# A change to a kernel

A Trainium2 kernel in Tile. Each change is traced through the code before it is run; then its result is given, and at the end why.

## The inputs

From the reference program:

~~~python
D_MODEL = 2048
BATCH = 1
SEQ = 256
DEPTH = 1
CHUNK = 64
N_META = 16
D_MIX = D_MODEL
D_POOL = D_MIX // 2
POOL_WINDOWS = (2, 4, 8, 16)
N_POOL_GROUPS = len(POOL_WINDOWS)
POOL_GROUP = D_POOL // N_POOL_GROUPS
D_ATT = D_MIX - D_POOL
HEAD_DIM = 128
N_HEADS = D_ATT // HEAD_DIM
D_IN = D_POOL + 3 * D_ATT + N_HEADS
D_FF = ((8 * D_MODEL // 3 + 255) // 256) * 256
Q_BLOCK = 128
EPS = 1e-6
kernel_name = "hymba_pool_fox_macaron_block"
_drawn_inputs = setup_inputs
def setup_inputs(seed: int = 0) -> dict:
    key = jax.random.key(seed)
    ks = jax.random.split(key, 20)
    f32 = jnp.float32
    def nrm(k, shape, s):
        return jax.random.normal(k, shape, f32) * s
    def gain(k, shape):
        return 1.0 + 0.05 * jax.random.normal(k, shape, f32)
    return {
        "x": jax.random.normal(ks[0], (BATCH, SEQ, D_MODEL), f32),
        "meta_tokens": nrm(ks[1], (N_META, D_MODEL), 1.0),
        "ffn1_norm": gain(ks[2], (DEPTH, D_MODEL)),
        "ffn1_w_gate": nrm(ks[3], (DEPTH, D_MODEL, D_FF), D_MODEL ** -0.5),
        "ffn1_w_up": nrm(ks[4], (DEPTH, D_MODEL, D_FF), D_MODEL ** -0.5),
        "ffn1_w_down": nrm(ks[5], (DEPTH, D_FF, D_MODEL), D_FF ** -0.5),
        "mix_norm": gain(ks[6], (DEPTH, D_MODEL)),
        "w_in": nrm(ks[7], (DEPTH, D_MODEL, D_IN), D_MODEL ** -0.5),
        "b_forget": jax.random.uniform(ks[8], (DEPTH, N_HEADS), f32, minval=1.0, maxval=5.0),
        "q_norm": gain(ks[9], (DEPTH, HEAD_DIM)),
        "k_norm": gain(ks[10], (DEPTH, HEAD_DIM)),
        "pool_w": nrm(ks[11], (DEPTH, N_POOL_GROUPS, POOL_GROUP, POOL_GROUP), POOL_GROUP ** -0.5),
        "pool_scale": 1.0 + 0.1 * jax.random.normal(ks[12], (DEPTH, D_POOL), f32),
        "w_out": nrm(ks[13], (DEPTH, D_MIX, D_MODEL), D_MIX ** -0.5),
        "ffn2_norm": gain(ks[14], (DEPTH, D_MODEL)),
        "ffn2_w_gate": nrm(ks[15], (DEPTH, D_MODEL, D_FF), D_MODEL ** -0.5),
        "ffn2_w_up": nrm(ks[16], (DEPTH, D_MODEL, D_FF), D_MODEL ** -0.5),
        "ffn2_w_down": nrm(ks[17], (DEPTH, D_FF, D_MODEL), D_FF ** -0.5),
    }
def setup_inputs(seed=0):
    import zlib
    import numpy as np
    out = dict(_drawn_inputs(seed))
    spreads = {}
    factors = {'q_norm': 6.121, 'k_norm': 6.045, 'ffn2_norm': 3.357}
    for name, (base, spread) in spreads.items():
        noise = np.random.default_rng([zlib.crc32(name.encode()), seed]).standard_normal(out[name].shape)
        drawn = base * np.exp(spread * noise) if base else spread * noise
        out[name] = __import__('jax').numpy.asarray(drawn.astype(out[name].dtype))
    for name, factor in factors.items():
        out[name] = (out[name] * factor).astype(out[name].dtype)
    return out
~~~

## The kernel

This version passes the check below.

~~~python
from contextlib import ExitStack
import concourse.bass as bass
import concourse.tile as tile
from concourse import mybir
from concourse._compat import with_exitstack
from concourse.masks import make_causal_mask, make_identity
F32 = mybir.dt.float32
F32R = mybir.dt.float32r
BF16 = mybir.dt.bfloat16
AF = mybir.ActivationFunctionType
ALU = mybir.AluOpType
P = 128
D = 2048
ND = D // P
FF = 5632
NF = FF // P
META = 16
SEQ = 256
L = META + SEQ
NH = 8
EPS = 1e-6
HALF = 8
THIRDS = ((0, 16), (16, 32), (32, 44))
WINDOWS = (2, 4, 8, 16)
G1, GM, G2, GQ, GK, PSC, BF = 0, 16, 32, 48, 49, 50, 58
NPAR = 64
@with_exitstack
def hymba_block(ctx: ExitStack, tc: tile.TileContext, t, out: bass.AP):
    nc = tc.nc
    const = ctx.enter_context(tc.tile_pool(name="const", bufs=1))
    rawp = ctx.enter_context(tc.tile_pool(name="rawp", bufs=7))
    hip = ctx.enter_context(tc.tile_pool(name="hip", bufs=4))
    lop = ctx.enter_context(tc.tile_pool(name="lop", bufs=4))
    actp = ctx.enter_context(tc.tile_pool(name="actp", bufs=1))
    tmp = ctx.enter_context(tc.tile_pool(name="tmp", bufs=2))
    tmp1 = ctx.enter_context(tc.tile_pool(name="tmp1", bufs=1))
    psa = ctx.enter_context(tc.tile_pool(name="psa", bufs=4, space=bass.MemoryType.PSUM))
    psb = ctx.enter_context(tc.tile_pool(name="psb", bufs=4, space=bass.MemoryType.PSUM))
    def ps_a(name):
        return psa.tile([P, 512], F32, tag="a", name=name)
    def ps_b(name):
        return psb.tile([P, 512], F32, tag="b", name=name)
    par = const.tile([P, NPAR], F32, tag="par", name="par")
    nc.scalar.dma_start(out=par, in_=t["par"])
    ones = const.tile([P, P], F32, tag="ones", name="ones")
    nc.vector.memset(ones, 1.0)
    ident = const.tile([P, P], F32, tag="ident", name="ident")
    make_identity(nc, ident)
    identb = const.tile([P, P], BF16, tag="identb", name="identb")
    make_identity(nc, identb)
    maskb = const.tile([P, P], BF16, tag="maskb", name="maskb")
    make_causal_mask(nc, maskb, mask_val=-1e30)
    nc.scalar.preload_act_table_set("natural_log_exp_and_others")
    h = []
    for q4 in range(4):
        hq = const.tile([P, 4, L], F32, tag=f"h{q4}", name=f"h{q4}")
        for k0 in (0, 2):
            nc.scalar.dma_start(
                out=hq[:, k0 : k0 + 2, :], in_=t["h0"][:, 4 * q4 + k0 : 4 * q4 + k0 + 2, :]
            )
        h += [hq[:, i, :] for i in range(4)]
    def split(src, n, tag, scale=None, name=""):
        hi = actp.tile([P, L], F32R, tag=f"{tag}h", name=f"{name}h")
        lo = actp.tile([P, L], F32R, tag=f"{tag}l", name=f"{name}l")
        if scale is None:
            nc.scalar.copy(hi[:, :n], src)
            nc.vector.tensor_tensor(
                out=lo[:, :n], in0=src, in1=hi[:, :n].bitcast(F32), op=ALU.subtract
            )
        else:
            nc.scalar.activation(hi[:, :n], src, AF.Copy, scale=scale)
            nc.vector.scalar_tensor_tensor(
                out=lo[:, :n], in0=src, scalar=scale, in1=hi[:, :n].bitcast(F32),
                op0=ALU.mult, op1=ALU.subtract,
            )
        return hi[:, :n], lo[:, :n]
    class Norm:
        def __init__(self, name, off):
            self.name, self.off, self.n, self.acc = name, off, L - off, None
            self.R = tmp1.tile([P, L], F32, tag="R", name=f"R_{name}")[:, : self.n]
        def add(self, i):
            sq = tmp.tile([P, L], F32, tag="sq", name=f"sq_{self.name}{i}")[:, : self.n]
            if self.acc is None:
                self.acc = tmp1.tile([P, L], F32, tag="acc", name=f"acc_{self.name}")[:, : self.n]
                nc.scalar.activation(self.acc, h[i][:, self.off :], AF.Square)
            else:
                nc.scalar.activation(sq, h[i][:, self.off :], AF.Square)
                nc.vector.tensor_add(self.acc, self.acc, sq)
        def finish(self):
            ps = ps_b(f"ps_{self.name}")[:, : self.n]
            nc.tensor.matmul(ps, ones, self.acc, start=True, stop=True)
            v = tmp1.tile([P, L], F32, tag="nv", name=f"v_{self.name}")[:, : self.n]
            nc.vector.tensor_scalar(v, ps, 1.0 / D, EPS, op0=ALU.mult, op1=ALU.add)
            rsqrt(self.R, v, self.n, self.name)
    def rsqrt(out_, v, n, name):
        y = tmp1.tile([P, 2 * L], F32, tag="ry", name=f"ry_{name}")[:, :n]
        s = tmp1.tile([P, 2 * L], F32, tag="rs", name=f"rs_{name}")[:, :n]
        nc.scalar.activation(y, v, AF.Ln)
        nc.scalar.activation(y, y, AF.Exp, scale=-0.5)
        nc.vector.tensor_mul(s, y, y)
        nc.vector.scalar_tensor_tensor(out=s, in0=s, scalar=-0.5, in1=v, op0=ALU.mult, op1=ALU.mult)
        nc.vector.scalar_tensor_tensor(out=out_, in0=s, scalar=1.5, in1=y, op0=ALU.add, op1=ALU.mult)
    items = []
    def W(src, nk, fn):
        items.append(("w", src, nk, fn))
    def C(fn):
        items.append(("c", None, 0, fn))
    def mm3(ps, whl, x, k, first, last):
        wh, wl = whl[0][:, k, :], whl[1][:, k, :]
        nc.tensor.matmul(ps, wh, x[0], start=first, stop=False)
        nc.tensor.matmul(ps, wh, x[1], start=False, stop=False)
        nc.tensor.matmul(ps, wl, x[0], start=False, stop=last)
    def run(items):
        DMA_AHEAD, SPLIT_AHEAD = 6, 2
        ws = [i for i, it in enumerate(items) if it[0] == "w"]
        raws, splits = {}, {}
        st = {"d": 0, "s": 0}
        def do_dma():
            n = st["d"]
            _, src, nk, _ = items[ws[n]]
            raw = rawp.tile([P, HALF, P], F32, tag="raw", name=f"raw{n}")[:, :nk, :]
            nc.sync.dma_start(out=raw, in_=src)
            raws[n] = raw
            st["d"] += 1
        def do_split():
            n = st["s"]
            nk = items[ws[n]][2]
            raw = raws.pop(n)
            hi = hip.tile([P, HALF, P], F32R, tag="hi", name=f"hi{n}")[:, :nk, :]
            lo = lop.tile([P, HALF, P], F32R, tag="lo", name=f"lo{n}")[:, :nk, :]
            nc.scalar.copy(hi, raw)
            nc.vector.tensor_tensor(out=lo, in0=raw, in1=hi.bitcast(F32), op=ALU.subtract)
            splits[n] = (hi, lo)
            st["s"] += 1
        n = 0
        for kind, _, _, fn in items:
            if kind == "c":
                fn()
                continue
            while st["d"] < min(n + 1 + DMA_AHEAD, len(ws)):
                do_dma()
            while st["s"] < min(n + 1 + (SPLIT_AHEAD if n > 8 else 1), len(ws)):
                do_split()
            fn(splits.pop(n))
            n += 1
    def ffn(name, wgu, wd, x, norm, off, after):
        T = L - off
        g = {}
        def gate_up(j):
            first = name == "f1" and j == 0
            units = ((0, 2), (2, 4), (4, 8), (8, 12), (12, 16)) if first else ((0, 8), (8, 16))
            pss = {}
            def start():
                pss[0] = ps_a(f"{name}g{j}")[:, :T]
                pss[1] = ps_b(f"{name}u{j}")[:, :T]
            C(start)
            for lo_, hi_ in units:
                if first:
                    for k in range(lo_, hi_):
                        C(lambda k=k: prep1(k))
                for w in range(2):
                    if name == "f1" and j == 1:
                        for k in range(2 * lo_ // 2 + 4 * w, 2 * lo_ // 2 + 4 * w + 4):
                            C(lambda k=k: norm.add(k))
                    def mul(whl, w=w, lo_=lo_, hi_=hi_):
                        for k in range(lo_, hi_):
                            mm3(pss[w], whl, x[k], k - lo_, k == 0, k == ND - 1)
                    hf = lo_ // HALF
                    W(wgu[j, w, hf, :, lo_ - hf * HALF : hi_ - hf * HALF, :], hi_ - lo_, mul)
            def evac():
                a = tmp.tile([P, L], F32, tag="ea", name=f"{name}a{j}")[:, :T]
                b = tmp.tile([P, L], F32, tag="eb", name=f"{name}b{j}")[:, :T]
                nc.vector.tensor_mul(a, pss[0], norm.R)
                nc.scalar.activation(a, a, AF.Silu)
                nc.vector.tensor_mul(b, pss[1], norm.R)
                nc.vector.tensor_mul(b, b, a)
                g[j] = split(b, T, f"g{j % 16}", name=f"{name}s{j}")
            return evac
        def down(d, third):
            f0, f1 = THIRDS[third]
            pss = {}
            for s in range(f0, f1, HALF):
                nk = min(HALF, f1 - s)
                def mul(whl, s=s, nk=nk):
                    if s == f0:
                        pss[0] = ps_a(f"{name}d{third}_{d}")[:, :T]
                    for k in range(s, s + nk):
                        mm3(pss[0], whl, g[k], k - s, k == f0, k == f1 - 1)
                W(wd[s // HALF, d, :, :nk, :], nk, mul)
            def evac():
                nc.vector.scalar_tensor_tensor(
                    out=h[d][:, off:], in0=pss[0], scalar=0.5, in1=h[d][:, off:],
                    op0=ALU.mult, op1=ALU.add,
                )
                if third == len(THIRDS) - 1:
                    after(d)
            C(evac)
        held = None
        held_j = 1 if name == "f1" else 0
        for third, (f0, f1) in enumerate(THIRDS):
            for j in range(f0, f1):
                evac = gate_up(j)
                if j == 0 and name == "f1":
                    held = evac
                    continue
                if j == held_j:
                    C(norm.finish)
                if held is not None:
                    C(held)
                    held = None
                C(evac)
            for d in range(ND):
                down(d, third)
    x1 = {}
    norm1 = Norm("n1", 0)
    def prep1(k):
        x1[k] = split(h[k], L, f"x{k}", scale=par[:, G1 + k : G1 + k + 1], name=f"x1_{k}")
    x2 = {}
    nm = {}
    def after1(d):
        if d == 0:
            nm["mix"] = Norm("nm", 0)
        nm["mix"].add(d)
        x2[d] = split(h[d], L, f"x{d}", scale=par[:, GM + d : GM + d + 1], name=f"x2_{d}")
    ffn("f1", t["wgu1"], t["wd1"], x1, norm1, 0, after1)
    cu = {}
    heads = [dict() for _ in range(NH)]
    mix = {}
    def in_tile(j, evac):
        pss = {}
        for hf in range(2):
            def mul(whl, hf=hf):
                if hf == 0:
                    pss[0] = ps_a(f"z{j}")[:, :L]
                for k in range(HALF):
                    kk = hf * HALF + k
                    mm3(pss[0], whl, x2[kk], k, kk == 0, kk == ND - 1)
            W(t["win"][j, hf], HALF, mul)
        C(lambda: evac(pss[0]))
    def forget(ps):
        R = nm["mix"].R
        x, e, d, p = (tmp1.tile([NH, L], F32, tag=f"f_{n}", name=f"f_{n}") for n in "xedp")
        nc.vector.tensor_mul(x, ps[:NH, :], R[:NH, :])
        nc.vector.tensor_scalar_add(x, x, par[:NH, BF : BF + 1])
        nc.scalar.activation(e, x, AF.Abs)
        nc.scalar.activation(e, e, AF.Exp, scale=-1.0)
        nc.vector.tensor_scalar_add(d, e, 2.0)
        nc.vector.reciprocal(d, d)
        nc.vector.tensor_mul(e, e, d)
        nc.vector.tensor_mul(d, e, e)
        nc.vector.tensor_scalar_mul(p, d, 1.0 / 17)
        for c in (15, 13, 11, 9, 7, 5, 3):
            nc.vector.scalar_tensor_tensor(
                out=p, in0=p, scalar=1.0 / c, in1=d, op0=ALU.add, op1=ALU.mult
            )
        nc.vector.scalar_tensor_tensor(out=p, in0=p, scalar=1.0, in1=e, op0=ALU.add, op1=ALU.mult)
        nc.vector.tensor_scalar_min(x, x, 0.0)
        nc.vector.scalar_tensor_tensor(out=x, in0=p, scalar=-2.0, in1=x, op0=ALU.mult, op1=ALU.add)
        nc.vector.memset(p, 1.0)
        nc.vector.tensor_tensor_scan(
            out=d, data0=p, data1=x, initial=0.0, op0=ALU.mult, op1=ALU.add
        )
        nc.vector.tensor_scalar_mul(e, d, -1.0)
        cu["q"] = tmp1.tile([P, 2, L], F32, tag="cuq", name="cuq")
        cu["k"] = tmp1.tile([P, 2, L], F32, tag="cuk", name="cuk")
        nc.vector.memset(cu["q"], 1.0)
        nc.vector.memset(cu["k"], 1.0)
        for hd in range(NH):
            r, pl = 32 * (hd % 4), hd // 4
            nc.gpsimd.dma_start(out=cu["q"][r + 1 : r + 2, pl, :], in_=d[hd : hd + 1, :])
            nc.gpsimd.dma_start(out=cu["k"][r : r + 1, pl, :], in_=e[hd : hd + 1, :])
    def evac_kqv(hd, what):
        def f(ps):
            H = heads[hd]
            R = nm["mix"].R
            o = META if what == "q" else 0
            z = tmp.tile([P, L], F32, tag=f"z{what}", name=f"z{what}{hd}")[:, o:]
            nc.vector.tensor_mul(z, ps[:, o:], R[:, o:])
            H[what] = z
            if what != "v":
                if "sq" not in H:
                    H["sq"] = tmp.tile([P, L + SEQ], F32, tag="sqkq", name=f"sqkq{hd}", bufs=1)
                part = slice(0, L) if what == "k" else slice(L, L + SEQ)
                nc.scalar.activation(H["sq"][:, part], z, AF.Square)
        return f
    gqs = const.tile([P, 1], F32, tag="gqs", name="gqs")
    nc.vector.tensor_scalar_mul(gqs, par[:, GQ : GQ + 1], 1.0 / (P ** 0.5))
    def st_norm(hd):
        H = heads[hd]
        n = L + SEQ
        v = tmp1.tile([P, 2 * L], F32, tag="nvkq", name=f"nvkq{hd}")[:, :n]
        for part in (slice(0, L), slice(L, n)):
            m = part.stop - part.start
            ps = ps_b(f"nkq{hd}_{part.start}")[:, :m]
            nc.tensor.matmul(ps, ones, H["sq"][:, part], start=True, stop=True)
            nc.vector.tensor_scalar(v[:, part], ps, 1.0 / P, EPS, op0=ALU.mult, op1=ALU.add)
        r = tmp1.tile([P, 2 * L], F32, tag="rkq", name=f"rkq{hd}")[:, :n]
        rsqrt(r, v, n, f"kq{hd}")
        for what, part, g in (("k", slice(0, L), par[:, GK : GK + 1]), ("q", slice(L, n), gqs)):
            nc.vector.scalar_tensor_tensor(
                out=H[what], in0=H[what], scalar=g, in1=r[:, part], op0=ALU.mult, op1=ALU.mult
            )
    KB = ((0, META), (META, P + META), (P + META, L))
    def st_vt(hd):
        H = heads[hd]
        ps = ps_b(f"vt{hd}")
        vt = tmp.tile([P, 3, P], F32, tag="vt", name=f"vt{hd}")
        for b, (k0, k1) in enumerate(KB):
            if b == 0:
                nc.tensor.matmul(ps[:META, :P], H["v"][:, k0:k1], ident, start=True, stop=True)
            else:
                nc.tensor.transpose(ps[:, b * P : b * P + P], H["v"][:, k0:k1], ident)
        nc.scalar.copy(vt[:META, 0, :], ps[:META, :P])
        nc.scalar.copy(vt[:, 1:3, :], ps[:, P : 3 * P].rearrange("p (b d) -> p b d", d=P))
        H["vt"] = vt
    QB = ((0, P, P + META, 0), (P, 2 * P, L, P + META))
    SW = P + META + L
    def st_qk(hd):
        H = heads[hd]
        ps = ps_b(f"s{hd}")
        for q0, q1, nk, s0 in QB:
            o = ps[:, s0 : s0 + nk]
            nc.tensor.matmul(o, H["q"][:, q0:q1], H["k"][:, :nk], start=True, stop=False)
            r, pl = 32 * (hd % 4), hd // 4
            nc.tensor.matmul(
                o, cu["q"][r : r + 2, pl, META + q0 : META + q1], cu["k"][r : r + 2, pl, :nk],
                start=False, stop=False,
            )
            nc.tensor.matmul(o[:, nk - P :], identb, maskb, start=False, stop=True)
        pr = tmp.tile([P, SW], F32, tag="pr", name=f"pr{hd}")
        st = tmp.tile([P, 8], F32, tag="st", name=f"st{hd}")
        for b, (q0, q1, nk, s0) in enumerate(QB):
            o = ps[:, s0 : s0 + nk]
            mx, sm = st[:, b : b + 1], st[:, 2 + b : 3 + b]
            nc.vector.tensor_reduce(out=mx, in_=o, axis=mybir.AxisListType.X, op=ALU.max, negate=True)
            nc.scalar.activation(pr[:, s0 : s0 + nk], o, AF.Exp, bias=mx, accum_out=sm)
        nc.vector.reciprocal(st[:, 4:6], st[:, 2:4])
        for b, (q0, q1, nk, s0) in enumerate(QB):
            nc.vector.tensor_scalar_mul(
                pr[:, s0 : s0 + nk], pr[:, s0 : s0 + nk], st[:, 4 + b : 5 + b]
            )
        H["pr"] = pr
    def st_pt(hd):
        H = heads[hd]
        pr = H["pr"]
        ps1, ps0 = ps_b(f"pt1_{hd}"), ps_b(f"pt0_{hd}")
        a, b = QB[0][3], QB[1][3]
        nc.tensor.matmul(ps0[:META, 0:P], pr[:, a : a + META], ident, start=True, stop=True)
        nc.tensor.matmul(ps0[:META, P : 2 * P], pr[:, b : b + META], ident, start=True, stop=True)
        nc.tensor.transpose(ps1[:, 0:P], pr[:, a + META : a + META + P], ident)
        nc.tensor.transpose(ps1[:, P : 2 * P], pr[:, b + META : b + META + P], ident)
        nc.tensor.transpose(ps1[:, 2 * P : 3 * P], pr[:, b + META + P : b + L], ident)
        pt0 = tmp.tile([META, 2 * P], F32, tag="pt0", name=f"pt0s_{hd}")
        pt1 = tmp.tile([P, 3 * P], F32, tag="pt1", name=f"pt1s_{hd}")
        nc.scalar.copy(pt0, ps0[:META, : 2 * P])
        nc.vector.tensor_copy(pt1, ps1[:, : 3 * P])
        H["pt"] = (pt0, pt1)
    def st_pv(hd):
        H = heads[hd]
        pt0, pt1 = H["pt"]
        vt = H["vt"]
        ps = ps_b(f"o{hd}")[:, :SEQ]
        nc.tensor.matmul(ps, vt[:META, 0, :], pt0, start=True, stop=False)
        nc.tensor.matmul(ps, vt[:, 1, :], pt1[:, : 2 * P], start=False, stop=False)
        nc.tensor.matmul(ps[:, P:], vt[:, 2, :], pt1[:, 2 * P :], start=False, stop=True)
        mix[NH + hd] = split(ps, SEQ, f"g{NH + hd}", name=f"mix{NH + hd}")
    pooled = {}
    def evac_pool(c):
        def f(ps):
            R = nm["mix"].R
            p0 = tmp.tile([P, L], F32, tag="pz", name=f"pz{c}")
            nc.vector.tensor_mul(p0, ps, R)
            w = WINDOWS[c // 2]
            s, step = p0, 1
            while step < w:
                s2 = tmp.tile([P, L], F32, tag="pw", name=f"pw{c}_{step}")
                a = 2 * step - 1
                nc.vector.tensor_add(s2[:, a:], s[:, a:], s[:, a - step : L - step])
                s, step = s2, 2 * step
            m = tmp.tile([P, SEQ], F32, tag="pm", name=f"pm{c}")
            nc.vector.scalar_tensor_tensor(
                out=m, in0=s[:, META:], scalar=1.0 / w, in1=p0[:, META:], op0=ALU.mult, op1=ALU.subtract
            )
            pooled[c] = split(m, SEQ, f"pl{c % 4}", name=f"pl{c}")
        return f
    def pool_mix(half):
        def mul(whl):
            for gi in range(2):
                gr = 2 * half + gi
                for dt in range(2):
                    ps = ps_b(f"pmx{gr}_{dt}")[:, :SEQ]
                    for ct in range(2):
                        mm3(ps, whl, pooled[2 * gr + ct], gi * 4 + ct * 2 + dt, ct == 0, ct == 1)
                    d = 2 * gr + dt
                    mix[d] = split(ps, SEQ, f"g{d}", scale=par[:, PSC + d : PSC + d + 1], name=f"mix{d}")
        return mul
    at = {}
    def later(slot, fn, *a):
        at.setdefault(slot, []).append(lambda: fn(*a))
    for hd in range(NH):
        b = 3 * hd + 3
        later(b, st_norm, hd)
        later(b + 1, st_vt, hd)
        later(b + 2, st_qk, hd)
        later(b + 4, st_pt, hd)
        later(b + 5, st_pv, hd)
    slot = 0
    order = [(32, forget)]
    for hd in range(NH):
        order += [(16 + hd, evac_kqv(hd, "k")), (8 + hd, evac_kqv(hd, "q")), (24 + hd, evac_kqv(hd, "v"))]
    order += [(c, evac_pool(c)) for c in range(6)]
    tail = [(c, evac_pool(c)) for c in (6, 7)]
    for n, (j, ev) in enumerate(order):
        in_tile(j, (lambda ps, ev=ev, n=n: (nm["mix"].finish() if n == 0 else None, ev(ps))))
        for fn in at.get(n, ()):
            C(fn)
    W(t["pw"][0], HALF, pool_mix(0))
    for j, ev in tail:
        in_tile(j, ev)
    for s in sorted(at):
        if s >= len(order):
            for fn in at[s]:
                C(fn)
    x3 = {}
    wps = {}
    def out_half(d, hf):
        def mul(whl):
            if hf == 0:
                wps[d] = ps_a(f"wo{d}")[:, :SEQ]
            for k in range(HALF):
                src = mix[NH + k] if hf == 0 else mix[k]
                mm3(wps[d], whl, src, k, hf == 0 and k == 0, hf == 1 and k == HALF - 1)
        W(t["wout"][d, hf], HALF, mul)
    def out_evac(d):
        def f():
            nc.vector.tensor_add(h[d][:, META:], wps[d], h[d][:, META:])
            if d == 0:
                nm["f2"] = Norm("n2", META)
            nm["f2"].add(d)
            x3[d] = split(
                h[d][:, META:], SEQ, f"x{d}", scale=par[:, G2 + d : G2 + d + 1], name=f"x3_{d}"
            )
        C(f)
    out_half(0, 0)
    W(t["pw"][1], HALF, pool_mix(1))
    out_half(1, 0)
    out_half(0, 1)
    out_evac(0)
    out_half(1, 1)
    out_evac(1)
    for d in range(2, ND):
        out_half(d, 0)
        out_half(d, 1)
        out_evac(d)
    class Late:
        @property
        def R(self):
            return nm["f2"].R
        def finish(self):
            nm["f2"].finish()
    def after2(d):
        nc.scalar.dma_start(out=out[d], in_=h[d][:, META:])
    ffn("f2", t["wgu2"], t["wd2"], x3, Late(), META, after2)
    run(items)
def _tiles(w):
    k, n = w.shape
    return w.reshape(k // P // HALF, HALF, P, n // P, P).transpose(3, 0, 2, 1, 4)
def kernel(**inputs):
    import numpy as np
    import concourse.bacc as bacc
    from concourse.bass_utils import run_bass_kernel_spmd
    f = {k: np.asarray(v) for k, v in inputs.items()}
    arrays = {}
    h0 = np.concatenate([f["meta_tokens"], f["x"][0]], axis=0)
    arrays["h0"] = h0.T.reshape(ND, P, L).transpose(1, 0, 2)
    for i, n in ((1, "ffn1"), (2, "ffn2")):
        gu = [_tiles(f[f"{n}_w_{w}"][0]) for w in ("gate", "up")]
        arrays[f"wgu{i}"] = np.stack(gu, axis=1)
        wd = f[f"{n}_w_down"][0]
        wd = np.concatenate([wd, np.zeros((4 * P, D), wd.dtype)], axis=0)
        arrays[f"wd{i}"] = wd.reshape(6, HALF, P, ND, P).transpose(0, 3, 2, 1, 4)
    win = f["w_in"][0]
    win = np.concatenate([win, np.zeros((D, P - NH), win.dtype)], axis=1)
    arrays["win"] = _tiles(win)
    arrays["wout"] = _tiles(f["w_out"][0])[:, ::-1]
    pw = f["pool_w"][0].reshape(2, 2, 2, P, 2, P)
    arrays["pw"] = pw.transpose(0, 3, 1, 2, 4, 5).reshape(2, P, HALF, P)
    par = np.zeros((P, NPAR), np.float32)
    for c, n in ((G1, "ffn1_norm"), (GM, "mix_norm"), (G2, "ffn2_norm")):
        par[:, c : c + ND] = f[n][0].reshape(ND, P).T
    par[:, GQ] = f["q_norm"][0]
    par[:, GK] = f["k_norm"][0]
    par[:, PSC : PSC + 8] = f["pool_scale"][0].reshape(8, P).T
    par[:NH, BF] = f["b_forget"][0]
    arrays["par"] = par
    nc = bacc.Bacc("TRN2", target_bir_lowering=False, num_devices=1)
    ins, t = {}, {}
    for n, a in arrays.items():
        a = np.ascontiguousarray(a)
        ins[f"in_{n}"] = a
        t[n] = nc.dram_tensor(f"in_{n}", a.shape, F32, kind="ExternalInput").ap()
    out = nc.dram_tensor("out_0", (ND, P, SEQ), F32, kind="ExternalOutput").ap()
    with tile.TileContext(nc) as tc:
        hymba_block(tc, t, out)
    r = run_bass_kernel_spmd(nc, [ins], core_ids=[0])
    o = r.results[0]["out_0"]
    return np.ascontiguousarray(o.reshape(D, SEQ).T)[None]
~~~

## The check

Each version is built for the chip and then run in the instruction-level simulator with its race detector on. The run must end, and the outputs must be finite and agree with the reference within bounds. A version can fail by a data race, a semaphore race, a deadlock, NaN or inf, wrong values, a read of memory that it has not written, or a refusal by the build. The simulator fills memory that was never written with NaN and refuses most reads of bytes that still belong to an earlier tile. Tile gives a tile its slot at its first write; tiles of one tag take their slots in the order in which the code first writes them, while other ready work may be reordered; a deadlock over slots is found when the kernel is built.

## Change 1, to the kernel above

~~~diff
--- before.py
+++ after.py
@@ -41,7 +41,7 @@
     def ps_b(name):
         return psb.tile([P, 512], F32, tag="b", name=name)
     par = const.tile([P, NPAR], F32, tag="par", name="par")
-    nc.scalar.dma_start(out=par, in_=t["par"])
+    nc.sync.dma_start(out=par, in_=t["par"])
     ones = const.tile([P, P], F32, tag="ones", name="ones")
     nc.vector.memset(ones, 1.0)
     ident = const.tile([P, P], F32, tag="ident", name="ident")
@@ -51,14 +51,13 @@
     maskb = const.tile([P, P], BF16, tag="maskb", name="maskb")
     make_causal_mask(nc, maskb, mask_val=-1e30)
     nc.scalar.preload_act_table_set("natural_log_exp_and_others")
-    h = []
-    for q4 in range(4):
-        hq = const.tile([P, 4, L], F32, tag=f"h{q4}", name=f"h{q4}")
-        for k0 in (0, 2):
-            nc.scalar.dma_start(
-                out=hq[:, k0 : k0 + 2, :], in_=t["h0"][:, 4 * q4 + k0 : 4 * q4 + k0 + 2, :]
-            )
-        h += [hq[:, i, :] for i in range(4)]
+    hs = [const.tile([P, 4, L], F32, tag=f"h{q}", name=f"h{q}") for q in range(4)]
+    h = [hs[k // 4][:, k % 4, :] for k in range(ND)]
+    FIRST = ((0, 2), (2, 4), (4, 8), (8, 12), (12, 16))
+    def load_h(k0, k1):
+        nc.sync.dma_start(
+            out=hs[k0 // 4][:, k0 % 4 : k0 % 4 + k1 - k0, :], in_=t["h0"][:, k0:k1, :]
+        )
     def split(src, n, tag, scale=None, name=""):
         hi = actp.tile([P, L], F32R, tag=f"{tag}h", name=f"{name}h")
         lo = actp.tile([P, L], F32R, tag=f"{tag}l", name=f"{name}l")
@@ -118,6 +117,8 @@
         def do_dma():
             n = st["d"]
             _, src, nk, _ = items[ws[n]]
+            if n % 2 == 0 and n < 2 * len(FIRST):
+                load_h(*FIRST[n // 2])
             raw = rawp.tile([P, HALF, P], F32, tag="raw", name=f"raw{n}")[:, :nk, :]
             nc.sync.dma_start(out=raw, in_=src)
             raws[n] = raw
@@ -148,7 +149,7 @@
         g = {}
         def gate_up(j):
             first = name == "f1" and j == 0
-            units = ((0, 2), (2, 4), (4, 8), (8, 12), (12, 16)) if first else ((0, 8), (8, 16))
+            units = FIRST if first else ((0, 8), (8, 16))
             pss = {}
             def start():
                 pss[0] = ps_a(f"{name}g{j}")[:, :T]
~~~

### Trace

1. The diff, hunk by hunk.
 - The load of `par` (tag `par`, [128, 64] fp32) moves from the scalar queue to the sync queue.
 - The eight scalar-queue loads of `h0` are removed. `hs` holds four tiles [P, 4, L], tags `h0`..`h3`, pool `const`, bufs=1. `h[k]` becomes `hs[k // 4][:, k % 4, :]`. `FIRST` names five ranges, and `load_h(k0, k1)` issues one sync-queue DMA.
 - `do_dma` calls `load_h(*FIRST[n // 2])` for even n below 10, before the raw load of the same n.
 - `gate_up` takes `units = FIRST` in place of the same literal.

2. Indices of `load_h`. (0,2): tile 0, slots 0:2, source 0:2. (2,4): tile 0, `k0 % 4` = 2, slots 2 : 2+4-2 = 4, source 2:4. (4,8): tile 1, slots 0:4. (8,12): tile 2, slots 0:4. (12,16): tile 3, slots 0:4. No range crosses a tile, and the union is 0..15, each once. Both sides have shape [128, k1-k0, 272]. The source `in_h0` is [128, 16, 272], so `t["h0"][:, k0:k1, :]` fits. The slice `k0 % 4 : k0 % 4 + k1 - k0` parses as 2 : 2 + 4 - 2, as intended.

3. Is `h[k]` the same view as before? Previously `hq[:, i, :]` with i in 0..3 in order of q4; k = 4*q4 + i gives `hs[q4][:, i, :]`. It is identical, [128, 272]. The comprehension variable `q` inside `hs` leaks nowhere. `ND` is global, and `hs` is local to the function, readable in the second comprehension's element expression by closure. The explicit `name=` and `tag=` are given, so no default is derived from a variable name.

4. Is each `h[k]` written before its first read in trace order? Tile records dependencies in the order in which instructions are traced, so a read traced before the write would meet unwritten bytes. The item list for `f1`, j=0: C(start), C(prep1 0), C(prep1 1), W0, W1, C(prep1 2), C(prep1 3), W2, W3, C(prep1 4..7), W4, W5, and so on. In `run`, a "c" item calls `fn()` at once and continues; `do_dma` is only reached at a "w" item.
 First trips: item 0, start, runs. Item 1 is `prep1(0)` with n = 0 and `st["d"]` = 0. No `do_dma` has run, so no `load_h` has run.

5. What does `prep1(0)` read? `split(h[0], L, "x0", scale=par[:, 0:1])` runs `nc.scalar.activation(hi[:, :n], src, AF.Copy, scale=scale)` with src = `hs[0][:, 0, :]`, then a vector `scalar_tensor_tensor` on the same src. Does anything write `hs[0]` earlier? `const.tile(...)` only names the tile; the old loop's DMAs are deleted, and the only remaining writes to `hs` are `load_h` and the `down` and `out_evac` evacuations much later. `load_h` is called only from `do_dma`. The calls between the tile creation and `run(items)` are list building, `Norm("n1", 0)`, which only creates tiles, and the `gqs` multiply, which reads `par`. So nothing writes it.

6. Does some prefetch precede the items? In `run`, after the definitions, comes `n = 0` and then `for kind, _, _, fn in items:` directly. There is no `do_dma` before the loop. The first `while st["d"] < min(n + 1 + DMA_AHEAD, len(ws))` is reached at W0, item index 3. There `st["d"]` runs from 0 to 7, so n=0,2,4,6 issue (0,2), (2,4), (4,8), (8,12). At W1, n=7; at W2, n=8 issues (12,16).

7. Which reads come late enough? `prep1(2)` and `prep1(3)` run after W1: (2,4) is issued at W0. `prep1(4..7)` after W3: issued. `prep1(8..11)` after W5: issued. `prep1(12..15)` after W7: (12,16) issued at W2. So only `prep1(0)` and `prep1(1)`, ahead of W0, read `h[0]` and `h[1]` before their load is traced.

8. What is the result of these two reads? Tile gives a tile its slot at its first write. The scalar activation reads `hs[0]` when the tile has had no write. Could the scheduler instead order the read after the DMA? Dependencies come from access history in trace order: the read is earlier, the load later, so the pair is write-after-read, and the load of (0,2) waits for the read. The read is never held for the load. Its bytes are unwritten: either the read of a tile without a slot is refused, or NaN is delivered. Both are a read of memory never written.

9. Could this instead be a deadlock? The read has no producer to wait for, and `const` tag `h0` has one user, so no slot cycle forms. The outcome as NaN downstream is possible if the read is let through: x1[0] NaN enters every matmul of gate 0. The underlying event, the read of unwritten memory, comes first.

10. Remaining places, briefly. `par` on the sync queue is traced ahead of `prep1` and of the `gqs` multiply, so its readers get a wait on its completion. Moving loads to the sync queue is legal; by the Trainium skill's DMA page, SP issues plain copies by HWDGE. Later reads of `h`, such as `norm.add(k)` in j = 1, follow all five loads: j = 1 starts at W10. Write-after-read between the (0,2) load and `prep1` is ordered by tracking. SBUF size is unchanged: the same four tiles of 4·272·4 = 4352 bytes per partition. The last weight indices do not touch `load_h`, since n < 10 is required.

11. Weighing. The rearranged load is correct in its indices and in four of its five ranges. The first range is issued inside `do_dma` at W0, after `prep1(0)` and `prep1(1)` have already been traced as readers. This holds on every schedule, as it follows from the item order. The forecast is a failure by a read of `hs[0]` before anything has written it; NaN in the outputs is the second candidate, should the read be admitted.

Verdict before the run: it reads memory that it has not written, or goes out of bounds (chance of passing: 3 in 100).

### Result

The version read memory that it had not written, or went out of bounds.

~~~text
RuntimeError: Attempt to read data for sbuf tensor h0_102 (id: 11) accessed memory that's uninitialized
~~~

## Trying a fix

Step 5 found this fault, and step 8 its outcome. Tensor h0_102 is the tile `h0`, that is `hs[0]`, read by `prep1(0)` before `load_h(0, 2)` is traced. The repair has to trace that load before the first item, keeping the sync-queue order.

~~~diff
--- before.py
+++ after.py
@@ -135,4 +135,5 @@
             st["s"] += 1
         n = 0
+        do_dma()
         for kind, _, _, fn in items:
             if kind == "c":
~~~

One `do_dma()` ahead of the items traces `load_h(0, 2)` and weight load 0 before `prep1(0)` and `prep1(1)`. At W0 the counter stands at 1 and still stops at 7, so the seven `rawp` slots hold the same loads, and the sync queue keeps its order. The other four ranges already precede their readers. No new space is taken. A second fault hidden by the first is the remaining risk, and it is small. Chance of passing: 95 in 100.

The patched version passed the check.

The run confirms that one `do_dma()` ahead of the items cures the fault; the patched version was not run on a chip. "before the first item" asks too much: the first item, `C(start)`, reads no `h`, and ahead of `prep1(0)` is enough. The patch keeps the order of the sync queue and gives up no part of the change. Calling `load_h(0, 2)` during setup, with `do_dma` skipping that range, would also do.

## Why change 1 failed

A read of unwritten memory can fail a version, by the check's text; that no wait makes a read follow a write traced after it is how the order of tracing works. Before the change, the `h0` loads stood in the setup, traced ahead of every item. A chip would be harmed too (not run): the two splits would take leftover SBUF bytes as the first two row blocks of the input.

The trace in hindsight. The forecast was right, and by the real cause. Steps 4 to 6 decided it, and they hold. The counts stand when recomputed: item index 3 for the first weight item, seven loads issued there, range (12, 16) at the third weight item, 4352 bytes per partition for each tile. One aside in step 9 is false: `x1[0]` enters only the k = 0 matmuls of gate 0 (three in `mm3`), not every matmul, although a NaN there would stay in the accumulated sum. The verdict does not rest on it. Step 8 left open whether the read would be refused or deliver NaN; the message settles that it was refused. Step 9's doubt about a deadlock is closed as well, since the simulator reached the read. The patched version passed with `load_h` itself and the other four ranges unchanged, which agrees with steps 2 and 7.

To carry over. When input loads are moved from straight-line setup into a prefetch helper called from an item loop, find for each loaded range the call that loads it, and check that this call runs before the first item that reads the range.
